# PEER phase: a larger share of the U dot products gathered by row (64 tokens in two copies), its dot and fetch schedule, and the gated one-hots made on ScalarE

A Trainium2 kernel in raw Bass, reviewed for correctness before it was run.

## The reference

~~~python
import jax, jax.numpy as jnp
from jax import lax
import numpy as np
D_MODEL = 1024
BATCH = 1
SEQ = 512
DEPTH = 2
N_MIXERS = 2
RWKV_HEAD_SIZE = 64
RWKV_HEADS = D_MODEL // RWKV_HEAD_SIZE
DECAY_LORA = 64
AAA_LORA = 64
GATE_LORA = 160
GN_EPS = 64e-5
N_SHIFT_BRANCHES = 6
POOL_WINDOWS = (2, 4, 8, 16)
POOL_GROUPS = 4
POOL_GROUP_WIDTH = D_MODEL // POOL_GROUPS
PEER_HEADS = 8
N_KEYS = 128
N_EXPERTS = N_KEYS * N_KEYS
PEER_TOPK = 16
PEER_DK = 256
PEER_DK_HALF = PEER_DK // 2
PEER_BLOCK = 128
ALPHA = (2 * DEPTH) ** 0.25
BETA = (8 * DEPTH) ** -0.25
LN_EPS = 1e-5
N_MOD = 6
kernel_name = 'hybrid_rwkv7_pool_peer_deepnorm_adaln'
def layer_norm(x, g, b):
    xf = x.astype(jnp.float32)
    mu = jnp.mean(xf, axis=-1, keepdims=True)
    var = jnp.mean(jnp.square(xf - mu), axis=-1, keepdims=True)
    return ((xf - mu) * lax.rsqrt(var + LN_EPS)).astype(x.dtype) * g + b
def wkv7_scan(r, decay, k, v, a_vec, b_vec):
    B, S, H, N = r.shape
    def step(state, inp):
        r_t, w_t, k_t, v_t, a_t, b_t = inp
        sa = jnp.einsum('bhvk,bhk->bhv', state, a_t)
        state = (state * w_t[:, :, None, :] + sa[..., None] * b_t[:, :, None, :]
                 + v_t[..., None] * k_t[:, :, None, :])
        y = jnp.einsum('bhvk,bhk->bhv', state, r_t)
        return state, y
    xs = tuple(jnp.moveaxis(t, 1, 0) for t in (r, decay, k, v, a_vec, b_vec))
    s0 = jnp.zeros((B, H, N, N), jnp.float32)
    _, ys = lax.scan(step, s0, xs)
    return jnp.moveaxis(ys, 0, 1)
def rwkv7_time_mix(h, mu, w_rkv, w0, w1, w2, a0, a1, a2, g1, g2, k_k, k_a, r_k, lnx_g, lnx_b, w_o):
    B, S, D = h.shape
    H, N = RWKV_HEADS, RWKV_HEAD_SIZE
    f32 = jnp.float32
    xx = jnp.pad(h, ((0, 0), (1, 0), (0, 0)))[:, :-1] - h
    xs = h[None] + xx[None] * mu[:, None, None, :]
    r, k, v = jnp.einsum('nbsd,nde->nbse', xs[:3], w_rkv)
    w = -jax.nn.softplus(-(w0 + jnp.tanh(xs[3] @ w1) @ w2).astype(f32)) - 0.5
    decay = jnp.exp(-jnp.exp(w))
    a = jax.nn.sigmoid(a0 + (xs[4] @ a1) @ a2)
    g = jax.nn.sigmoid(xs[5] @ g1) @ g2
    kk = (k * k_k).astype(f32).reshape(B, S, H, N)
    kk = kk * lax.rsqrt(jnp.maximum(jnp.sum(kk * kk, axis=-1, keepdims=True), 1e-24))
    k = k * (1 + (a - 1) * k_a)
    rh, kh, vh, ah = (t.astype(f32).reshape(B, S, H, N) for t in (r, k, v, a))
    y = wkv7_scan(rh, decay.reshape(B, S, H, N), kh, vh, -kk, kk * ah)
    ym = jnp.mean(y, axis=-1, keepdims=True)
    yv = jnp.mean(jnp.square(y - ym), axis=-1, keepdims=True)
    y = ((y - ym) * lax.rsqrt(yv + GN_EPS)).reshape(B, S, D) * lnx_g + lnx_b
    bonus = jnp.sum(rh * kh * r_k, axis=-1, keepdims=True) * vh
    y = (y + bonus.reshape(B, S, D)).astype(h.dtype)
    return (y * g) @ w_o
def multiscale_pool_mix(h, w_in, w_grp, scale, w_out):
    B, S, D = h.shape
    z = (h @ w_in).astype(jnp.float32).reshape(B, S, POOL_GROUPS, POOL_GROUP_WIDTH)
    cs = jnp.cumsum(z, axis=1)
    t = jnp.arange(S)
    pooled = []
    for gi, win in enumerate(POOL_WINDOWS):
        cg = cs[:, :, gi]
        lag = jnp.pad(cg, ((0, 0), (win, 0), (0, 0)))[:, :S]
        cnt = jnp.minimum(t + 1, win).astype(jnp.float32)[None, :, None]
        pooled.append((cg - lag) / cnt)
    p = (jnp.stack(pooled, axis=2) - z).astype(h.dtype)
    y = jnp.einsum('bsgc,gce->bsge', p, w_grp).reshape(B, S, D) * scale
    return y @ w_out
def peer_ffn(h, w_q, keys, u_tab, v_tab):
    B, S, D = h.shape
    K = PEER_TOPK
    q = (h @ w_q).reshape(B, S, PEER_HEADS, 2, PEER_DK_HALF)
    s = jnp.einsum('bshpd,hpkd->bshpk', q, keys).astype(jnp.float32)
    s_top, i_top = lax.top_k(s, K)
    cand = (s_top[..., 0, :, None] + s_top[..., 1, None, :]).reshape(B, S, PEER_HEADS, K * K)
    cand_idx = (i_top[..., 0, :, None] * N_KEYS + i_top[..., 1, None, :]).reshape(B, S, PEER_HEADS, K * K)
    best, pos = lax.top_k(cand, K)
    idx = jnp.take_along_axis(cand_idx, pos, axis=-1)
    gate = jax.nn.softmax(best, axis=-1).astype(h.dtype)
    nb = B * (S // PEER_BLOCK)
    hb = h.reshape(nb, PEER_BLOCK, D)
    ib = idx.reshape(nb, PEER_BLOCK, PEER_HEADS, K)
    gb = gate.reshape(nb, PEER_BLOCK, PEER_HEADS, K)
    def block(args):
        hx, ix, gx = args
        u_sel = jnp.take(u_tab, ix, axis=0)
        act = jax.nn.gelu(jnp.einsum('thkd,td->thk', u_sel, hx), approximate=False)
        v_sel = jnp.take(v_tab, ix, axis=0)
        return jnp.einsum('thk,thkd->td', gx * act, v_sel)
    return lax.map(block, (hb, ib, gb)).reshape(B, S, D)
def _normal(key, shape, scale):
    return jax.random.normal(key, shape, jnp.float32) * scale
def setup_inputs(seed: int = 0) -> dict:
    key = jax.random.key(seed)
    ks = list(jax.random.split(key, 32))
    D = D_MODEL
    n_rwkv = (DEPTH + 1) // 2
    n_pool = DEPTH // 2
    H, N = RWKV_HEADS, RWKV_HEAD_SIZE
    return {
        'x': _normal(ks[0], (BATCH, SEQ, D), 1.0),
        'c': _normal(ks[1], (BATCH, D), 1.0),
        'ada_w': _normal(ks[2], (DEPTH, D, N_MOD * D), D ** -0.5),
        'ada_b': _normal(ks[3], (DEPTH, N_MOD * D), 0.02),
        'ln_g': 1.0 + _normal(ks[4], (DEPTH, 2, D), 0.05),
        'ln_b': _normal(ks[5], (DEPTH, 2, D), 0.02),
        'rw_mu': jax.random.uniform(ks[6], (n_rwkv, N_SHIFT_BRANCHES, D), jnp.float32),
        'rw_w_rkv': _normal(ks[7], (n_rwkv, 3, D, D), D ** -0.5),
        'rw_w0': jax.random.uniform(ks[8], (n_rwkv, D), jnp.float32, -6.0, -1.0),
        'rw_w1': _normal(ks[9], (n_rwkv, D, DECAY_LORA), 0.5 * D ** -0.5),
        'rw_w2': _normal(ks[10], (n_rwkv, DECAY_LORA, D), 0.5 * DECAY_LORA ** -0.5),
        'rw_a0': _normal(ks[11], (n_rwkv, D), 0.1),
        'rw_a1': _normal(ks[12], (n_rwkv, D, AAA_LORA), D ** -0.5),
        'rw_a2': _normal(ks[13], (n_rwkv, AAA_LORA, D), AAA_LORA ** -0.5),
        'rw_g1': _normal(ks[14], (n_rwkv, D, GATE_LORA), D ** -0.5),
        'rw_g2': _normal(ks[15], (n_rwkv, GATE_LORA, D), GATE_LORA ** -0.5),
        'rw_k_k': 0.85 + _normal(ks[16], (n_rwkv, D), 0.05),
        'rw_k_a': 1.0 + _normal(ks[17], (n_rwkv, D), 0.05),
        'rw_r_k': _normal(ks[18], (n_rwkv, H, N), 0.1),
        'rw_lnx_g': 1.0 + _normal(ks[19], (n_rwkv, D), 0.05),
        'rw_lnx_b': _normal(ks[20], (n_rwkv, D), 0.02),
        'rw_w_o': _normal(ks[21], (n_rwkv, D, D), BETA * D ** -0.5),
        'pl_w_in': _normal(ks[22], (n_pool, D, D), D ** -0.5),
        'pl_w_grp': _normal(ks[23], (n_pool, POOL_GROUPS, POOL_GROUP_WIDTH, POOL_GROUP_WIDTH), POOL_GROUP_WIDTH ** -0.5),
        'pl_scale': 1.0 + _normal(ks[24], (n_pool, D), 0.1),
        'pl_w_out': _normal(ks[25], (n_pool, D, D), BETA * D ** -0.5),
        'pe_w_q': _normal(ks[26], (DEPTH, D, PEER_HEADS * PEER_DK), D ** -0.5),
        'pe_keys': _normal(ks[27], (DEPTH, PEER_HEADS, 2, N_KEYS, PEER_DK_HALF), PEER_DK_HALF ** -0.5),
        'pe_u': _normal(ks[28], (DEPTH, N_EXPERTS, D), D ** -0.5),
        'pe_v': _normal(ks[29], (DEPTH, N_EXPERTS, D), BETA),
    }
def reference(x, c, ada_w, ada_b, ln_g, ln_b, rw_mu, rw_w_rkv, rw_w0, rw_w1, rw_w2, rw_a0, rw_a1, rw_a2,
              rw_g1, rw_g2, rw_k_k, rw_k_a, rw_r_k, rw_lnx_g, rw_lnx_b, rw_w_o,
              pl_w_in, pl_w_grp, pl_scale, pl_w_out, pe_w_q, pe_keys, pe_u, pe_v):
    B = x.shape[0]
    cond = jax.nn.silu(c)
    for i in range(DEPTH):
        mod = (cond @ ada_w[i] + ada_b[i]).reshape(B, N_MOD, D_MODEL)[:, :, None, :]
        shift1, scale1, gate1, shift2, scale2, gate2 = (mod[:, n] for n in range(N_MOD))
        j = i // N_MIXERS
        h = x * (1 + scale1) + shift1
        if i % N_MIXERS == 0:
            y = rwkv7_time_mix(h, rw_mu[j], rw_w_rkv[j], rw_w0[j], rw_w1[j], rw_w2[j], rw_a0[j], rw_a1[j],
                               rw_a2[j], rw_g1[j], rw_g2[j], rw_k_k[j], rw_k_a[j], rw_r_k[j],
                               rw_lnx_g[j], rw_lnx_b[j], rw_w_o[j])
        else:
            y = multiscale_pool_mix(h, pl_w_in[j], pl_w_grp[j], pl_scale[j], pl_w_out[j])
        x = layer_norm(ALPHA * x + gate1 * y, ln_g[i, 0], ln_b[i, 0])
        h = x * (1 + scale2) + shift2
        y = peer_ffn(h, pe_w_q[i], pe_keys[i], pe_u[i], pe_v[i])
        x = layer_norm(ALPHA * x + gate2 * y, ln_g[i, 1], ln_b[i, 1])
    return x
_drawn_inputs = setup_inputs
def setup_inputs(seed=0):
    import zlib
    import numpy as np
    out = dict(_drawn_inputs(seed))
    spreads = {}
    factors = {'rw_w1': 2.95, 'rw_w2': 3.056, 'rw_a0': 3.197, 'rw_lnx_g': 3.126, 'rw_lnx_b': 4.54}
    for name, (base, spread) in spreads.items():
        noise = np.random.default_rng([zlib.crc32(name.encode()), seed]).standard_normal(out[name].shape)
        drawn = base * np.exp(spread * noise) if base else spread * noise
        out[name] = __import__('jax').numpy.asarray(drawn.astype(out[name].dtype))
    for name, factor in factors.items():
        out[name] = (out[name] * factor).astype(out[name].dtype)
    return out
~~~

## The kernel before

This version passed the check below.

Parts that the change does not touch are left out, as marked.

~~~python
from contextlib import ExitStack
import concourse.bass as bass
from concourse import mybir
F32 = mybir.dt.float32
F32R = mybir.dt.float32r
U32 = mybir.dt.uint32
BF16 = mybir.dt.bfloat16
ALU = mybir.AluOpType
ACT = mybir.ActivationFunctionType
AX = mybir.AxisListType
P = 128
HEAD = 64
TOPK = 16
POOL_WINDOWS = (2, 4, 8, 16)
DEPTH = 2
ALPHA = (2 * DEPTH) ** 0.25
LN_EPS = 1e-5
GN_EPS = 64e-5
N_MOD = 6
LOG_DECAY = -float(2.718281828459045 ** -0.5)
LOWEST = -3.0e38
class Chain:
    def __init__(self, eng, sem, per=0):
        self.eng, self.sem, self.per, self.base, self.n, self.turn = eng, sem, per, 0, 0, None
    def __call__(self, ins):
        self.send(ins)
        self.wait()
    def send(self, ins):
        ins.then_inc(self.sem, 1)
        self.n += 1
    def wait(self):
# ... lines 32 to 42 left out
def signals(nc, ctx, prefix, made, last):
    def sem(name):
        made.append(nc.alloc_semaphore(prefix + name))
# ... lines 46 to 65 left out
FIRST_MODS = 2
BESIDE_PRODUCTS = DEPTH * N_MOD - FIRST_MODS
AT_COND, AT_BIAS = 88, 96
COLS = AT_BIAS + DEPTH * N_MOD * 8
SCAN_LEVELS = 5
HALF_P = P // 2
# ... lines 72 to 81 left out
def turn_ready(pe, const, x_sb, banks, ready_turned, ready_made):
    TT, KT = x_sb.shape[1], x_sb.shape[2] // P
# ... lines 84 to 89 left out
def modulate_ready(nc, act, const, layer, which, banks, hT, k, ready_turned, ready_made):
    S = hT.shape[2] - P
# ... lines 92 to 102 left out
def turn_last(pe, const, x_sb, banks, x_turned):
    TT, KT = x_sb.shape[1], x_sb.shape[2] // P
    for k in range(KT):
        pe.transpose(banks[k][:, 0:P], x_sb[:, TT - 1, k * P:(k + 1) * P], const["ident"][:]).then_inc(x_turned, 1)
def modulate_last(nc, dve, const, layer, which, banks, hT, x_turned, h_made):
    KT, S = hT.shape[1], hT.shape[2]
# ... lines 109 to 112 left out
def scan_begin(nc, made, arena, D):
    sem = signals(nc, None, "scan_", made, False)
    KT = D // P
    RH = D // HEAD // 2
    RT = RH * HEAD // P
    SH = RH // 2
    RD = RH * HEAD
    H = HALF_P
# ... lines 121 to 132 left out
CENTRE = -LOG_DECAY * P / 2
def phase_rwkv_products(nc, made, const, arena, rw, sc, xT, p, cols_in, const_in, heads_in, scan_in, ada, mod_rows):
    with ExitStack() as ctx:
        sem = signals(nc, ctx, "rwp_", made, False)
        KT, S = xT.shape[1], xT.shape[2]
        D = KT * P
        TT = S // P
        HALF = D // 2
        DL, AL, GL = p["w1"].shape[1], p["a1"].shape[1], p["g1"].shape[1]
        GR = GL - P
        NH = D // HEAD
# ... lines 144 to 148 left out
        OWN, MORE = KT, TT
# ... lines 150 to 158 left out
        NF = 4
# ... lines 160 to 162 left out
        NG, NV = TT, 5 * KT
        mod_w = [rw[n][:, t] for n in ("g", "v") for t in range(NG)]
        NM = len(mod_w)
        beside = rw["aT"][:].rearrange("p k s -> p (k s)")
        mod_sum = [mod_acc[:], beside[:, 0:D]]
        QUARTER = D // 4
# ... lines 169 to 173 left out
        RING = 6
        ps = ctx.enter_context(nc.psum_tensor("rwp_ps", [P, 8, 512], F32))
# ... lines 176 to 187 left out
        H, RT = HALF_P, D // HEAD // 2 * HEAD // P
# ... lines 189 to 205 left out
        TW = V0 + RING
        V6 = TW + 1
        S0 = V6 + KT - RING
        TA = S0 + 2 * TT
        TG = TA + 1
        C0 = TG + 2
        GA = C0 + 2
        A0 = GA + TT
        GB = A0 + KT
        END = GB + TT
# ... lines 216 to 286 left out
        def _(pool):
# ... lines 288 to 298 left out
            for m in range(RT):
                ins = g.tensor_scalar(t0[:, m], rw["kT"][:, m, 0:P], c_kk[:, m:m + 1], None, ALU.mult)
            ins.then_inc(kk_made, 1)
            g.memset(state[:], 0.0)
            g.memset(inv[:], 0.0).then_inc(ready, 1)
        @block.vector
        def _(dve):
# ... lines 306 to 370 left out
            for i, n in enumerate(xs_order):
# ... lines 372 to 379 left out
                if n == 3:
                    n16 = rw["n16"]
                    dve.wait_ge(norm_step, KT)
                    v.tensor_scalar(n16[:], norm_bank[0:NH, :], 1e-24, None, ALU.max).then_inc(norm_max, 1)
                for _ in range(mods_after.get(n, 0) * KT):
                    add_mod(mods)
# ... lines 386 to 420 left out
            for m in range(RT):
                ins = v.tensor_scalar(factor[:, m], rw["aT"][:, m, 0:P], c_ka[:, m:m + 1], omka[:, m:m + 1], ALU.mult, ALU.add)
            ins.then_inc(factor_made, 1)
            ch.send(v.tensor_tensor(t1[:], t0[:], rw["aT"][:, 0:RT, 0:P], ALU.mult))
            dve.wait_ge(factor_made, 1)
# ... lines 426 to 582 left out
        def _(act):
# ... lines 584 to 648 left out
            take_gates(1)
def spread(cols, n):
    return cols.unsqueeze(2).to_broadcast([P, cols.shape[1], n])
def phase_rwkv_scan(nc, made, const, sc, rw, p, D, S, w_o, w_out):
    with ExitStack() as ctx:
        sem = signals(nc, ctx, "scan_", made, True)
        KT, TT = D // P, S // P
        NH = D // HEAD
        RH = NH // 2
        RT = RH * HEAD // P
        STREAMS, SH = 2, RH // 2
        RD = RH * HEAD
        H = HALF_P
        ROUNDS = 2 * TT
        LV = SCAN_LEVELS
# ... lines 664 to 678 left out
        XY = [ctx.enter_context(nc.psum_tensor(f"scan_xy{s}", [P, 2, 512], F32)) for s in range(STREAMS)]
        tB = [xy[:, :, 0:SH * H].rearrange("p b (i q) -> p b i q", q=H) for xy in XY]
        gB = ctx.enter_context(nc.psum_tensor("scan_g", [P, 4, 512], F32))
# ... lines 682 to 684 left out
        G = [XY[0][:, 0], XY[0][:, 1], XY[1][:, 0], XY[1][:, 1], gB[:, 0], gB[:, 1], XY[1][:, 0], XY[1][:, 1]]
# ... lines 686 to 732 left out
        def _(pool):
            g = nc.gpsimd
            ch = Chain(pool, sem("pool"))
            def prepare_keys(K):
                r, c, mine = where(K)
                pool.wait_ge(bonus_done, K)
                for m in range(RT):
                    n = RT * r + m
                    ins = g.tensor_scalar(t0[:, m], rw["kT"][:, n, c * P:(c + 1) * P], c_kk[:, n:n + 1], None, ALU.mult)
                ins.then_inc(kk_made, 1)
                pool.wait_ge(stage_made, K)
                for m in range(RT):
                    n = RT * r + m
                    ins = g.tensor_scalar(factor[:, m], rw["aT"][:, n, c * P:(c + 1) * P], c_ka[:, n:n + 1], omka[:, n:n + 1],
                                          ALU.mult, ALU.add)
                ins.then_inc(factor_made, 1)
                pool.wait_ge(factor_made, 2 * K + 1)
                g.tensor_tensor(factor[:], factor[:], chunk("kT", K), ALU.mult).then_inc(factor_made, 1)
# ... lines 751 to 775 left out
        def _(dve):
# ... lines 777 to 801 left out
            def take_pairs(K, s):
                mine = slice(SH * s, SH * s + SH)
                dve.wait_ge(m4_made, RH * K + SH * (s + 1))
                for h in range(2):
                    part = half_of[h]
                    ins = v.tensor_tensor(pm[part, mine], m4[part, K % 2, mine, part],
                                          pairs[part].unsqueeze(1).to_broadcast([H, SH, H]), ALU.mult)
                ins.then_inc(pm_made, 1)
            def take_level(K, n, s):
                dve.wait_ge(z_done, STREAMS * LV * K + STREAMS * n + (s + 1))
                v.tensor_tensor(zs[:, SH * s:SH * s + SH], zb[s], levels[:, n].unsqueeze(1).to_broadcast([P, SH, H]),
                                ALU.mult).then_inc(zs_made, 1)
            def centre_y(K):
# ... lines 815 to 817 left out
                if K > 0:
                    dve.wait_ge(y_finished, K)
                v.tensor_tensor(heads(yc[:]), heads(yB), spread(st1[:], HEAD), ALU.subtract).then_inc(yc_made, 1)
            def take_variance(K):
                dve.wait_ge(sq_made, K + 1)
# ... lines 823 to 827 left out
            def add_state(K):
# ... lines 829 to 834 left out
                ch.wait()
                v.tensor_tensor(state[:, mine], state[:, mine], spread(fac[:, K // 2 % 2, mine], P), ALU.mult).then_inc(state_made, 1)
            def round(K, coming, past):
                for s in range(STREAMS):
# ... lines 839 to 863 left out
            K = ROUNDS - 1
# ... lines 865 to 875 left out
        def _(act):
# ... lines 877 to 942 left out
            K = ROUNDS - 1
# ... lines 944 to 948 left out
        def _(pe):
# ... lines 950 to 963 left out
            def sum_bonus(K):
                r, c, mine = where(K)
                pe.wait_ge(rk_made, K + 1)
                if K >= 2:
                    pe.wait_ge(state_made, min(K - 1, ROUNDS - 2))
                for m in range(RT):
                    for h in range(2):
# ... lines 971 to 1148 left out
            K = ROUNDS - 1
            make_u(K)
            make_y(K)
def load_norm_rows(sp, kept, layer, which, mod_rows, ln_g, ln_b, loaded):
    D = ln_g.shape[0]
# ... lines 1154 to 1184 left out
SPLIT_EARLY = 5
AHEAD_OF_NORM = 2
IN_EARLY = 5
def phase_mixer_out(nc, made, const, arena, kept, y_rows, w, x, load_norm, h_next, load_next):
    with ExitStack() as ctx:
        sem = signals(nc, ctx, "out0_", made, False)
        xt, gate, g_row, b_row = kept["x"], kept["gate"], kept["g_row"], kept["b_row"]
        TT, D = xt.shape[1], xt.shape[2]
        KT, S = D // P, TT * P
        nt = norm_tiles(arena, sem, D, TT)
        yhi, ylo = arena("yhi", [P, KT, S], F32R), arena("ylo", [P, KT, S], F32R)
        ps = ctx.enter_context(nc.psum_tensor("out0_ps", [P, 8, 512], F32))
# ... lines 1197 to 1275 left out
def phase_pool_mixer(nc, made, const, arena, base, kept, w_in, load_norm, p, h_next, load_next, mixer_h, mixer_at):
    with ExitStack() as ctx:
        sem = signals(nc, ctx, "pool_", made, False)
        xt, gate, g_row, b_row = kept["x"], kept["gate"], kept["g_row"], kept["b_row"]
        TT, D = xt.shape[1], xt.shape[2]
        KT, S = D // P, TT * P
        GROUPS = len(POOL_WINDOWS)
        TPG = KT // GROUPS
        PAD = 16
        FIRST = 4
# ... lines 1286 to 1294 left out
        TURN_HERE = slice(P, (TT - 1) * P)
# ... lines 1296 to 1301 left out
        ps = ctx.enter_context(nc.psum_tensor("pool_ps", [P, 8, 512], F32))
# ... lines 1303 to 1334 left out
        def _(pe):
# ... lines 1336 to 1379 left out
            for t in range(TT):
# ... lines 1381 to 1383 left out
                for k in range(KT):
                    if t == 0:
                        pe.wait_ge(ylo_made, max(k + 1, 2))
                        pe.wait_ge(wlo_made, k + 1)
                    elif t == 1:
# ... lines 1389 to 1479 left out
                                       op0=ALU.mult, op1=ALU.subtract).then_inc(p_made, 1)
            split_w(KT - 1)
            for m in range(KT):
                dve.wait_ge(yhi_made, m + 1)
                v.scalar_tensor_tensor(out=lo[:, m], in0=ring[m], scalar=scale[:, m:m + 1], in1=hi[:, m].bitcast(F32),
                                       op0=ALU.mult, op1=ALU.subtract).then_inc(ylo_made, 1)
            dve.wait_ge(rows_loaded, 48)
            for t in range(TT):
                dve.wait_ge(y_done, t + 1)
                norm_sum(nc, ch, nt, t, of_tile[t % 2], xt[:, t], gate)
                norm_out(nc, dve, ch, nt, t, of_tile[t % 2], xt[:, t], g_row, b_row)
    return loaded
H_AT, U_AT, MIXER_H_AT = 82688, 40192, 78336
HEAD_TILES = 7
BETWEEN_TILES = 10
BLOCK_TILES = 16
NU, NH, NL = 6, 3, 4
TURN = 12
NG = 8
OWN = 32
COPIES = 4
FIRST_DOTS = 8
HEAD_DOTS = 10
BETWEEN_DOTS = 8
IDX_LAG = 4
MOVE_LAST, ROWS_AT, ROW_LEAD, AT_ONCE, WEIGH_AT = 5, 4, 4, 2, 5
FULL_ROWS = 4
CAND = FULL_ROWS * TOPK + (TOPK - FULL_ROWS) * FULL_ROWS
EARLY_ROWS = 8
ACT_GATES = 3
MOVE_AT, OWN_GELU_AT, OWN_TURN_AT, DOTS_END = 14, 16, 20, 3
EXP_AT, TURN_AT, OWN_BY = 4, 3, 6
TURN_IN = 6
WITH_NORM = 3
FETCH_LAG = 3
def phase_peer(nc, made, const, arena, kept, pe_t, name, layer, w_q, keysT, uT, u_rows, v_tab, v_rows, mod_rows, w_dram, gelu_dram,
               load_norm, loaded, dst, w_next=None):
    with ExitStack() as ctx:
        sem = signals(nc, ctx, name + "_", made, True)
        x_sb = kept["x"]
        TT, D = x_sb.shape[1], x_sb.shape[2]
        KT, S = D // P, TT * P
        DT, GT = TT - 1, TT - 1
        SD = DT * P
        HEADS = w_q.shape[0]
        SLOTS = HEADS * TOPK
        ET = uT.shape[0]
        G = 4
        GROUPS = P // G
        A_TILE = GROUPS // BLOCK_TILES
        AT_BETWEEN = HEADS * HEAD_TILES
        AT_BLOCKS = AT_BETWEEN + BETWEEN_TILES
        AT_LAST = AT_BLOCKS + DT * BLOCK_TILES
        AT_IOTA = AT_BLOCKS + OWN_BY // A_TILE
        LAST_TILES = ET - AT_LAST
        HALF, HALF_TILES, PIECES = GROUPS // 2, BLOCK_TILES // 2, 4
        assert LAST_TILES >= NU + HALF_TILES and GROUPS % BLOCK_TILES == 0
        UD = SD - OWN
        OT, OWN_SLOTS, HEAD_OWN = DT - 1, SLOTS // COPIES, TOPK // COPIES
        DOTS = SLOTS + OWN_SLOTS
        MIXED = FIRST_DOTS + (HEADS - 2) * HEAD_DOTS + BETWEEN_DOTS
        own = slice(P - OWN, P)
        copies = [slice(OWN * c, OWN * (c + 1)) for c in range(COPIES)]
        AT_DOTS = MIXED
        IN_BLOCKS = DOTS - AT_DOTS
        V_TURNS = (ET - NU - 2) // TURN
        assert V_TURNS * TURN + NU + 2 == ET
        def dots_by(e):
            if e < AT_BETWEEN:
                n, r = divmod(e, HEAD_TILES)
                if n < 2:
                    return FIRST_DOTS * r // HEAD_TILES if n == 1 else 0
                return FIRST_DOTS + HEAD_DOTS * (n - 2) + HEAD_DOTS * r // HEAD_TILES
            if e < AT_BLOCKS:
                return AT_DOTS - BETWEEN_DOTS + max(0, min(e - AT_BETWEEN - HEAD_OWN, HEAD_OWN))
            if e < AT_IOTA:
                return AT_DOTS - HEAD_OWN + A_TILE * (e - AT_BLOCKS)
            if e < AT_LAST:
                return AT_DOTS + IN_BLOCKS * (e - AT_IOTA) // (AT_LAST - AT_IOTA)
            return DOTS
        def dot_of(m):
            if m < FIRST_DOTS:
                return False, m
            q, i = divmod(m - FIRST_DOTS, HEAD_DOTS)
            if q < HEADS - 2:
                half, r = divmod(i, HEAD_DOTS // 2)
                if r in (1, 3):
                    return True, HEAD_OWN * q + 2 * half + r // 2
                return False, FIRST_DOTS + q * (HEAD_DOTS - HEAD_OWN) + 3 * half + r // 2
            if m < MIXED:
                return True, OWN_SLOTS - (MIXED - m)
            return False, m - OWN_SLOTS
        def ready_by(e):
            heads = min((e - IDX_LAG) // HEAD_TILES, HEADS)
            if heads < 2:
                return TOPK if e >= HEAD_TILES + NH else 0
            if heads < HEADS - 1:
                return FIRST_DOTS + HEAD_DOTS * min(heads, HEADS - 2)
            return MIXED - HEAD_OWN if e < AT_BETWEEN + MOVE_LAST + 2 + NH else DOTS
        def rows_after(e):
            return min(EARLY_ROWS + e + 1, SLOTS)
        hhi, hlo = pe_t["hhi"], pe_t["hlo"]
        slotT = arena("slotT", [P, 3, SD])
        over_row, over_h = Arena(nc, name + "nx", arena.offset, arena.end), Arena(nc, name + "nh", arena.offset, arena.end)
        row = arena("row", [P, NG, D])
        x_own = row[:, NG - 1]
        if w_next is not None:
            next_raw, next_lo = over_row("w", [P, KT, D]), over_h("w", [P, KT, D], F32R)
            assert over_row.offset <= arena.offset
            next_hi = Arena(nc, name + "nhi", pe_t["at"], arena.end)("w", [P, KT, D], F32R)
        idx, dots = arena("idx", [P, 2, SLOTS], U32), arena("dots", [P, SLOTS])
# ... lines 1591 to 1623 left out
        wb = middle("wb", [P, 2, P, P // 2])
        hot_i = kept["b_row"][:].rearrange("p (b g q) -> p b g q", b=2, q=P)
        pair = [kept[n][:].rearrange("p (s g q) -> p s g q", s=2, q=P) for n in ("gate", "g_row")]
        late = Arena(nc, arena.prefix + "l", shared, arena.end)
# ... lines 1628 to 1632 left out
        pf = [kept[n][:, 0:SD] for n in ("gate", "g_row", "b_row")]
        assert len(pf) == NH
        acc = ctx.enter_context(nc.psum_tensor(f"{name}_acc", [P, TT, D], F32))
        ub = [acc[:, DT - 1, b * 512:(b + 1) * 512] for b in range(2)]
# ... lines 1637 to 1639 left out
        h_own = acc[:, 1]
        hb = [b.rearrange("p (t i) -> p t i", i=P) for b in four[0:2]]
        iota_p = four[3][:, 0:P]
        hb3 = four + [acc[:, 2 + b // 2, (b % 2) * 512:(b % 2 + 1) * 512] for b in range(4)]
        x_turned, h_made, hhi_made, hlo_made = sem("x_turned"), sem("h_made"), sem("hhi"), sem("hlo")
        w_loaded, u_loaded = loaded["w"], loaded["u"]
        q_done, q_taken, s_done, s_taken = sem("q_done"), sem("q_taken"), sem("s_done"), sem("s_taken")
        less_made, all_less, exp_made, slots_made = sem("less"), sem("all_less"), sem("exp"), sem("slots")
        slots_turned, slotT_made = sem("slots_turned"), sem("slotT")
        gel_stored = [sem(f"gel{q}_stored") for q in range(NL)]
        uhi_made, ulo_made, act_done, gel_made = sem("uhi"), sem("ulo"), sem("act_done"), sem("gel")
        whi_made, wlo_made, iota_made = sem("whi"), sem("wlo"), sem("iota")
        j_made, i_made, spread_done, taken = sem("hot_j"), sem("hot_i"), sem("spread"), sem("taken")
        w_stored = [sem("w0_stored"), sem("w1_stored")]
        v_loaded = [sem(f"v{q}_loaded") for q in range(NU)]
        gl_loaded = [sem(f"gl{q}_loaded") for q in range(NU)]
        wt_loaded = [sem(f"wt{q}_loaded") for q in range(NU // 2)]
        vhi_made, vlo_made, pf_made, phi_made, plo_made = sem("vhi"), sem("vlo"), sem("pf"), sem("phi"), sem("plo")
        out_done, rows_loaded = sem("out_done"), sem("rows_loaded")
        tile_done, stored = sem("tile_done"), sem("stored")
        mixer_turned, mixer_made = sem("mixer_turned"), sem("mixer_made")
        mixer_banks = [acc[:, t, b * 512:b * 512 + 2 * P] for t in (0, GT) for b in range(2)]
        next_loaded = [sem(f"next{k}_loaded") for k in range(KT)] if w_next is not None else None
        next_rounded, next_split = sem("next_hi"), sem("next_lo")
        s_dve, spare, spare_sp, spare_act = sem("dve"), sem("spare"), sem("spare_sp"), sem("spare_act")
# ... lines 1665 to 1667 left out
        h_copied, h_own_made, idx_moved, dots_moved = sem("h_copied"), sem("h_own"), sem("idx_moved"), sem("dots_moved")
        own_gelu, own_made, own_turned, own_taken, gated = sem("own_gelu"), sem("own"), sem("own_turned"), sem("own_taken"), sem("gated")
        with nc.Block() as block:
            @block.sync
            def _(sp):
# ... lines 1673 to 1689 left out
                def load_v(q, e):
                    q = q % NU
                    sp.dma_start(vr[:, q], v_tab[bass.ds(e * P, P), :]).then_inc(v_loaded[q], 16)
                    if q % 2 == 0:
                        sp.dma_start(wt[:, q // 2].rearrange("p b i t -> p b (i t)"),
                                     w_dram[:, :, :, bass.ds(e, 2)].rearrange("b h j i t -> j (b h) (i t)")).then_inc(wt_loaded[q // 2], 16)
                    sp.dma_start(gl[:, q, 0:UD], gelu_dram[bass.ds(e, 1)].rearrange("a j t -> (a j) t")).then_inc(gl_loaded[q], 16)
                def next_v(q, e):
                    sp.wait_ge(out_done, e + 1)
                    hold(sp, spare_sp)
                    load_v(q, e + NU)
                def move_idx(n):
                    sp.wait_ge(idx_made, n + 1)
                    for c in range(COPIES):
                        at = n * TOPK + c * HEAD_OWN
                        sp.dma_start(idx_own[copies[c], n * HEAD_OWN:(n + 1) * HEAD_OWN],
                                     idx[own, 0, at:at + HEAD_OWN]).then_inc(idx_moved, 16)
                load_head(1)
                for c in range(COPIES):
# ... lines 1709 to 1712 left out
                for e in range(ET):
# ... lines 1714 to 1720 left out
                    if e == AT_BLOCKS + MOVE_AT:
                        sp.wait_ge(dot_done, MIXED)
                        to = dots_turned[own].rearrange("t (n c i) -> t n c i", c=COPIES, i=HEAD_OWN)
                        for c in range(COPIES):
                            sp.dma_start(to[:, :, c], dots_own[copies[c]].rearrange("t (n i) -> t n i", i=HEAD_OWN)).then_inc(dots_moved, 16)
                    hh, r = divmod(e - AT_BLOCKS, HALF_TILES)
                    if 1 <= hh <= 2 * DT and r < PIECES:
                        if r == 0:
                            sp.wait_ge(taken, HALF * hh)
                        store_piece(hh - 1, r)
                    if e == ET - NU:
                        for half in range(2):
                            sp.wait_ge(w_stored[half], 16 * PIECES * DT)
                        sp.wait_ge(spread_done, GROUPS * DT)
                    if e >= ET - NU:
                        load_v(e - (ET - NU), e - (ET - NU))
# ... lines 1737 to 1758 left out
            def _(pe):
                turn_last(pe, const, x_sb, hb3, x_turned)
                def query(n):
# ... lines 1762 to 1764 left out
                    for s in range(2):
# ... lines 1766 to 1768 left out
                        for k in range(KT):
                            if n == 0:
                                pe.wait_ge(h_made, k + 1)
                                mm = pe.matmul(qb[s], wq[:, 0, k, cs], hT[:, k], start=(k == 0), stop=(k == KT - 1))
                            else:
                                pe.matmul(qb[s], whi[:, n % 2, k, cs], hhi[:, k], start=(k == 0), stop=False)
                                pe.matmul(qb[s], whi[:, n % 2, k, cs], hlo[:, k], start=False, stop=False)
                                mm = pe.matmul(qb[s], wlo[:, n % 2, k, cs], hhi[:, k], start=False, stop=(k == KT - 1))
                        mm.then_inc(q_done, 1)
                def scores(n):
# ... lines 1779 to 1783 left out
                def u_product(e):
                    pe.wait_ge(ulo_made, e + 1)
                    if e >= 2:
                        pe.wait_ge(gel_made, e - 1)
                    n = 0
                    for k in range(KT):
                        if e == AT_BLOCKS - TURN_AT + 1 and k == TURN_IN:
                            pe.wait_ge(slots_made, 1)
                            turn_slots(0)
                            turn_slots(1)
                        for a, h in ((uhi[:, e % NH, k], hhi), (uhi[:, e % NH, k], hlo), (ulo[:, e % NU, k], hhi)):
                            mm = pe.matmul(ub[e % 2][:, 0:UD], a, h[:, k, 0:UD], start=(n == 0), stop=(n == 3 * KT - 1))
                            n += 1
                    mm.then_inc(act_done, 1)
                def spread_group(n):
                    pe.wait_ge(gated, ACT_GATES * (n + 1))
                    pe.wait_ge(i_made, n + 1)
                    if n >= 2:
                        pe.wait_ge(taken, n - 1)
                    for q in range(G):
                        mm = pe.matmul(hb[n % 2][:, q], pair[n % 2][:, 1, q], hot_i[:, n % 2, q], start=True, stop=True)
                    mm.then_inc(spread_done, 1)
                def turn_slots(q):
                    for t in range(DT):
                        mm = pe.transpose(four[q % 2][:, t * P:(t + 1) * P], slots[:, q, t], const["ident"][:])
                    mm.then_inc(slots_turned, 1)
                for e in range(ET):
                    n, r = divmod(e, HEAD_TILES)
                    if n < HEADS and r == 0:
                        query(n)
# ... lines 1814 to 1816 left out
                    if e == AT_BLOCKS + OWN_TURN_AT:
                        pe.wait_ge(own_made, 1)
                        pe.matmul(four[2][:, 0:OWN], dots_turned[own], const["ident"][own, own], start=True, stop=True).then_inc(own_turned, 1)
                    u_product(e)
                    if e == AT_BLOCKS - TURN_AT + 1:
                        pe.wait_ge(slotT_made, 1)
                        turn_slots(2)
                    if n < HEADS and r == 0:
                        scores(n)
                    if AT_BLOCKS <= e < AT_LAST:
                        for n in range(A_TILE * (e - AT_BLOCKS), A_TILE * (e - AT_BLOCKS + 1)):
                            spread_group(n)
                def v_tile(q, t, begin=False, end=False):
                    ts = slice(t * P, (t + 1) * P)
                    for half in range(2):
# ... lines 1832 to 1836 left out
                    return mm
                def v_product(q, e, begin=False):
                    pe.wait_ge(vlo_made, e + 1)
                    pe.wait_ge(plo_made, e + 1)
# ... lines 1841 to 1868 left out
            def _(act):
                a = nc.scalar
                def tile_step(e):
                    act.wait_ge(act_done, e + 1)
                    if e >= NL:
                        act.wait_ge(gel_stored[e % NL], 16 * (e // NL))
                    a.activation(gel[:, e % NL], ub[e % 2][:, 0:UD], ACT.Gelu).then_inc(gel_made, 1)
                    n = e + NH
                    if n < ET:
# ... lines 1878 to 1898 left out
                def take_slots(q):
                    act.wait_ge(slots_turned, q + 1)
                    a.activation(slotT[:, q], four[q % 2][:, 0:SD], ACT.Copy).then_inc(slotT_made, 1)
                def take_group(n):
                    hh, q = divmod(n, HALF)
                    act.wait_ge(spread_done, n + 1)
                    if q == 0 and hh >= 2:
                        act.wait_ge(w_stored[hh % 2], 16 * PIECES * (hh // 2))
                    a.activation(wb[:, hh % 2, :, q * G:(q + 1) * G], hb[n % 2].rearrange("p t i -> p i t"), ACT.Copy).then_inc(taken, 1)
                def gate_group(n):
                    act.wait_ge(j_made, n + 1)
                    if n >= 2:
                        act.wait_ge(spread_done, n - 1)
                    if n * G == UD:
                        act.wait_ge(own_taken, 1)
                    for q in range(ACT_GATES):
                        a.activation(hot_i[:, n % 2, q], pair[n % 2][:, 0, q], ACT.Copy,
                                     scale=slotT[:, 0, n * G + q:n * G + q + 1]).then_inc(gated, 1)
                def take_v(q, turns, e):
                    act.wait_ge(v_loaded[q % NU], 16 * (TURN // NU) * turns + 16 * (q // NU) + 16)
                    if q >= NH:
                        act.wait_ge(out_done, e - (NH - 1))
                    a.activation(vhi[:, q % NH], vr[:, q % NU], ACT.Copy).then_inc(vhi_made, 1)
                def take_p(q, e):
                    act.wait_ge(pf_made, e + 1)
                    if q >= NH:
                        act.wait_ge(out_done, e - (NH - 1))
                    a.activation(phi[:, q % NH], pf[q % NH], ACT.Copy).then_inc(phi_made, 1)
# ... lines 1927 to 1936 left out
                for e in range(ET):
                    n, r = divmod(e, HEAD_TILES)
                    if n < HEADS and r == 0:
                        take_query(n)
# ... lines 1941 to 1949 left out
                    if e == AT_BLOCKS + OWN_GELU_AT:
                        act.wait_ge(dots_moved, 16 * COPIES)
                        a.activation(dots_turned[own], dots_turned[own], ACT.Gelu).then_inc(own_gelu, 1)
                    if e == AT_BLOCKS + OWN_TURN_AT:
                        act.wait_ge(own_turned, 1)
                        a.activation(slotT[:, 0, UD:SD], four[2][:, 0:OWN], ACT.Copy).then_inc(own_taken, 1)
                    if n < HEADS and r == 0:
                        take_scores(n)
# ... lines 1958 to 1996 left out
            def _(pool):
# ... lines 1998 to 2001 left out
                def fetch_u(m):
                    mine, s = dot_of(m)
                    if mine:
                        pool.wait_ge(idx_moved, 16 * COPIES * (s // HEAD_OWN + 1))
                    else:
                        pool.wait_ge(idx_made, s // TOPK + 1)
                    if m >= NG:
                        pool.wait_ge(dot_done, m - NG + 1)
                    fetch(u_rows, idx_own[:, s:s + 1] if mine else idx[:, 1, s:s + 1], m)
                def fetch_v(s):
                    if s < NG:
                        pool.wait_ge(dot_done, DOTS - NG + s + 1)
                    else:
                        pool.wait_ge(acc_made, s - NG + 1)
                    fetch(v_rows, idx[:, 1, s:s + 1], DOTS + s)
# ... lines 2017 to 2023 left out
                    pool.wait_ge(whi_made, 2 * (n - 1) + (half + 1))
                    g.tensor_tensor(wlo[:, n % 2, ks].rearrange("p k e -> p (k e)"), wq[:, n % 2, ks].rearrange("p k e -> p (k e)"),
                                    whi[:, n % 2, ks].bitcast(F32).rearrange("p k e -> p (k e)"), ALU.subtract).then_inc(wlo_made, 1)
                for k in range(KT):
                    pool.wait_ge(hhi_made, k + 1)
                    g.tensor_tensor(hlo[:, k], hT[:, k], hhi[:, k].bitcast(F32), ALU.subtract).then_inc(hlo_made, 1)
                n_u, n_v = 0, 0
                for e in range(ET):
                    low_u(e)
                    n, r = divmod(e - NH, HEAD_TILES)
                    if 0 <= n < HEADS - 1 and r in (1, 3):
                        low_query(n + 1, r // 2)
                    for _ in range(HEAD_OWN if e == AT_BETWEEN + MOVE_LAST + 2 + NH else AT_ONCE):
                        if e >= FETCH_LAG and n_u < min(NG + dots_by(e - FETCH_LAG), ready_by(e)):
                            fetch_u(n_u)
                            n_u += 1
                    if e >= AT_LAST + ROWS_AT:
                        fetch_v(n_v)
                        n_v += 1
                assert n_u == DOTS
                for e in range(ET):
                    q = e % NU
                    pool.wait_ge(vhi_made, e + 1)
                    g.tensor_tensor(vlo[:, q], vr[:, q], vhi[:, e % NH].bitcast(F32), ALU.subtract).then_inc(vlo_made, 1)
                    for _ in range(AT_ONCE):
                        if n_v < min(rows_after(e) + ROW_LEAD, SLOTS):
                            fetch_v(n_v)
                            n_v += 1
                assert n_v == SLOTS
                if w_next is not None:
                    for k in range(IN_EARLY):
# ... lines 2055 to 2057 left out
            def _(dve):
# ... lines 2059 to 2061 left out
                dve.wait_ge(h_rows_loaded, 32)
                dve.wait_ge(h_copied, 16 * COPIES)
                ch(v.scalar_tensor_tensor(out=x_own, in0=h_rows[1][:], scalar=1.0, in1=x_own, op0=ALU.add, op1=ALU.mult))
                ch.send(v.scalar_tensor_tensor(out=h_rows[1][:], in0=h_rows[1][:], scalar=1.0, in1=x_sb[:, GT], op0=ALU.add, op1=ALU.mult))
# ... lines 2066 to 2072 left out
                def dot(m):
                    mine, s = dot_of(m)
                    dve.wait_ge(row_loaded[m % NG], 16 * (m // NG + 1))
                    v.scalar_tensor_tensor(out=row[:, m % NG], in0=row[:, m % NG], scalar=1.0, in1=h_own if mine else h_g, op0=ALU.mult,
                                           op1=ALU.mult, accum_out=(dots_own if mine else dots)[:, s:s + 1]).then_inc(dot_done, 1)
                def add_row(s):
                    at = DOTS + s
# ... lines 2080 to 2139 left out
                v.sem_inc(all_less, 1)
                assert n_dots[0] == AT_DOTS - BETWEEN_DOTS
                heads = slots[:, 0].rearrange("p t (h k) -> p (t h) k", k=TOPK)
                may_dot[0] = AT_DOTS
                dve.wait_ge(exp_made, 1)
                ch(v.tensor_reduce(total[:], heads, AX.X, ALU.add))
                ch(v.reciprocal(total[:], total[:]))
                v.tensor_tensor(heads, heads, spread(total[:], TOPK), ALU.mult).then_inc(slots_made, 1)
                dve.wait_ge(slots_made, 1)
                ch.send(v.tensor_copy(gate_g[:], slots[:, 0, GT]))
                ch(v.tensor_copy(p_g[own], slots[own, 0, OT]))
                for _ in range(BETWEEN_DOTS - HEAD_OWN):
                    fill()
                dve.wait_ge(slotT_made, 3)
                numbers = const["iota"][:]
                for n in range(DT * GROUPS):
                    if n == OWN_BY:
                        dve.wait_ge(dot_done, MIXED)
                        v.tensor_copy(iota_p, const["iota"][:]).then_inc(iota_made, 1)
                        dve.wait_ge(iota_made, 1)
                        numbers = iota_p
                    if n >= 2:
                        dve.wait_ge(spread_done, n - 1)
                        dve.wait_ge(gated, ACT_GATES * (n - 1))
                    v.tensor_tensor(pair[n % 2], numbers.unsqueeze(1).unsqueeze(1).to_broadcast([P, 2, G, P]),
                                    slotT[:, 1:3, n * G:(n + 1) * G].unsqueeze(3).to_broadcast([P, 2, G, P]), ALU.is_equal).then_inc(j_made, 1)
                    if n * G == UD:
                        dve.wait_ge(own_taken, 1)
                    for q in range(n * G + ACT_GATES, (n + 1) * G):
                        ins = v.tensor_scalar(hot_i[:, n % 2, q % G], numbers, slotT[:, 1, q:q + 1], slotT[:, 0, q:q + 1], ALU.is_equal,
                                              ALU.mult)
                    ins.then_inc(i_made, 1)
                    if n == A_TILE * (OWN_GELU_AT + 2):
                        dve.wait_ge(own_gelu, 1)
                        v.tensor_tensor(dots_turned[own], dots_turned[own], p_g[own], ALU.mult).then_inc(own_made, 1)
                    if n < OWN_BY:
                        may_dot[0] = AT_DOTS - HEAD_OWN + min(n, HEAD_OWN)
                    else:
                        may_dot[0] = AT_DOTS + IN_BLOCKS * (n + 1 - OWN_BY) // (DT * GROUPS - OWN_BY)
                    while n_dots[0] < may_dot[0]:
                        fill()
                for m in range(n_dots[0], DOTS):
                    dot(m)
                n_dots[0] = DOTS
# ... lines 2184 to 2195 left out
                while n_rows < WEIGH_AT:
                    add_row(n_rows)
                    n_rows += 1
                dve.wait_ge(spread_done, DT * GROUPS)
                dve.wait_ge(w_stored[1], 16 * PIECES * DT)
                ch(v.memset(gl[:, :, UD:SD], 1.0))
# ... lines 2202 to 2228 left out
def hybrid_trunk(nc, x, xT, ada, ln_g, ln_b, cols_in, const_in, heads_in, scan_in, rw_w_rkv, rw_w0, rw_w1, rw_w2, rw_a1, rw_a2,
# ... lines 2230 to 2232 left out
    S, D = x.shape
    KT, TT = D // P, S // P
    dram = lambda name, shape: nc.dram_tensor(name, shape, F32, kind="Internal").ap()
# ... lines 2236 to 2276 left out
    E = pe_v.shape[0] // DEPTH
# ... lines 2278 to 2285 left out
_INS = ["x", "xT", "ada", "ln_g", "ln_b", "cols", "const", "heads", "scan", "rw_w_rkv", "rw_w0", "rw_w1", "rw_w2", "rw_a1", "rw_a2",
# ... lines 2287 to 2303 left out
def laid_out(np, inputs):
# ... lines 2305 to 2315 left out
    L, D, _ = w_q.shape
    H = keys.shape[1]
# ... lines 2318 to 2322 left out
def kernel(**inputs):
# ... lines 2324 to 2329 left out
    for name in _INS:
        a = np.ascontiguousarray(inputs[name])
        arrays[f"in_{name}"] = a
        args.append(nc.dram_tensor(f"in_{name}", a.shape, mybir.dt.from_np(a.dtype), kind="ExternalInput").ap())
    args.append(nc.dram_tensor("out", arrays["in_x"].shape, F32, kind="ExternalOutput").ap())
# ... lines 2335 to 2338 left out
~~~

## The change

The change widens the band of tokens whose expert activations come from gathered rows instead of the dense U product. It goes from 32 tokens in four partition copies to 64 tokens in two, so each dense U product streams 320 columns instead of 352. The dot schedule is re-derived for 192 dots: twelve per head, sixteen between heads and blocks, and the rest spread over the block groups. To give VectorE room for the extra dots, ScalarE now makes all four gated one-hot tiles of a group, and the separate VectorE semaphore for them goes away.

~~~diff
--- before.py
+++ after.py
@@ -1488,28 +1488,28 @@
                 dve.wait_ge(y_done, t + 1)
                 norm_sum(nc, ch, nt, t, of_tile[t % 2], xt[:, t], gate)
                 norm_out(nc, dve, ch, nt, t, of_tile[t % 2], xt[:, t], g_row, b_row)
     return loaded
-H_AT, U_AT, MIXER_H_AT = 82688, 40192, 78336
+H_AT, U_AT, MIXER_H_AT = 82432, 40448, 78336
 HEAD_TILES = 7
 BETWEEN_TILES = 10
 BLOCK_TILES = 16
 NU, NH, NL = 6, 3, 4
 TURN = 12
 NG = 8
-OWN = 32
-COPIES = 4
+OWN = 64
+COPIES = 2
 FIRST_DOTS = 8
-HEAD_DOTS = 10
-BETWEEN_DOTS = 8
+HEAD_DOTS = 12
+BETWEEN_DOTS = 16
 IDX_LAG = 4
 MOVE_LAST, ROWS_AT, ROW_LEAD, AT_ONCE, WEIGH_AT = 5, 4, 4, 2, 5
 FULL_ROWS = 4
 CAND = FULL_ROWS * TOPK + (TOPK - FULL_ROWS) * FULL_ROWS
 EARLY_ROWS = 8
-ACT_GATES = 3
+LAST_AT_ONCE = 4
 MOVE_AT, OWN_GELU_AT, OWN_TURN_AT, DOTS_END = 14, 16, 20, 3
-EXP_AT, TURN_AT, OWN_BY = 4, 3, 6
+EXP_AT, TURN_AT, OWN_BY = 4, 3, 10
 TURN_IN = 6
 WITH_NORM = 3
 FETCH_LAG = 3
 def phase_peer(nc, made, const, arena, kept, pe_t, name, layer, w_q, keysT, uT, u_rows, v_tab, v_rows, mod_rows, w_dram, gelu_dram,
@@ -1536,8 +1536,9 @@
         assert LAST_TILES >= NU + HALF_TILES and GROUPS % BLOCK_TILES == 0
         UD = SD - OWN
         OT, OWN_SLOTS, HEAD_OWN = DT - 1, SLOTS // COPIES, TOPK // COPIES
         DOTS = SLOTS + OWN_SLOTS
+        assert HEAD_DOTS == 3 * HEAD_OWN // 2
         MIXED = FIRST_DOTS + (HEADS - 2) * HEAD_DOTS + BETWEEN_DOTS
         own = slice(P - OWN, P)
         copies = [slice(OWN * c, OWN * (c + 1)) for c in range(COPIES)]
         AT_DOTS = MIXED
@@ -1550,9 +1551,9 @@
                 if n < 2:
                     return FIRST_DOTS * r // HEAD_TILES if n == 1 else 0
                 return FIRST_DOTS + HEAD_DOTS * (n - 2) + HEAD_DOTS * r // HEAD_TILES
             if e < AT_BLOCKS:
-                return AT_DOTS - BETWEEN_DOTS + max(0, min(e - AT_BETWEEN - HEAD_OWN, HEAD_OWN))
+                return AT_DOTS - BETWEEN_DOTS + max(0, min(2 * (e - AT_BETWEEN - 4), HEAD_OWN))
             if e < AT_IOTA:
                 return AT_DOTS - HEAD_OWN + A_TILE * (e - AT_BLOCKS)
             if e < AT_LAST:
                 return AT_DOTS + IN_BLOCKS * (e - AT_IOTA) // (AT_LAST - AT_IOTA)
@@ -1561,12 +1562,12 @@
             if m < FIRST_DOTS:
                 return False, m
             q, i = divmod(m - FIRST_DOTS, HEAD_DOTS)
             if q < HEADS - 2:
-                half, r = divmod(i, HEAD_DOTS // 2)
-                if r in (1, 3):
-                    return True, HEAD_OWN * q + 2 * half + r // 2
-                return False, FIRST_DOTS + q * (HEAD_DOTS - HEAD_OWN) + 3 * half + r // 2
+                three, r = divmod(i, 3)
+                if r:
+                    return True, HEAD_OWN * q + 2 * three + r - 1
+                return False, FIRST_DOTS + q * (HEAD_DOTS - HEAD_OWN) + three
             if m < MIXED:
                 return True, OWN_SLOTS - (MIXED - m)
             return False, m - OWN_SLOTS
         def ready_by(e):
@@ -1648,9 +1649,9 @@
         slots_turned, slotT_made = sem("slots_turned"), sem("slotT")
         gel_stored = [sem(f"gel{q}_stored") for q in range(NL)]
         uhi_made, ulo_made, act_done, gel_made = sem("uhi"), sem("ulo"), sem("act_done"), sem("gel")
         whi_made, wlo_made, iota_made = sem("whi"), sem("wlo"), sem("iota")
-        j_made, i_made, spread_done, taken = sem("hot_j"), sem("hot_i"), sem("spread"), sem("taken")
+        j_made, spread_done, taken = sem("hots"), sem("spread"), sem("taken")
         w_stored = [sem("w0_stored"), sem("w1_stored")]
         v_loaded = [sem(f"v{q}_loaded") for q in range(NU)]
         gl_loaded = [sem(f"gl{q}_loaded") for q in range(NU)]
         wt_loaded = [sem(f"wt{q}_loaded") for q in range(NU // 2)]
@@ -1795,10 +1796,9 @@
                             mm = pe.matmul(ub[e % 2][:, 0:UD], a, h[:, k, 0:UD], start=(n == 0), stop=(n == 3 * KT - 1))
                             n += 1
                     mm.then_inc(act_done, 1)
                 def spread_group(n):
-                    pe.wait_ge(gated, ACT_GATES * (n + 1))
-                    pe.wait_ge(i_made, n + 1)
+                    pe.wait_ge(gated, G * (n + 1))
                     if n >= 2:
                         pe.wait_ge(taken, n - 1)
                     for q in range(G):
                         mm = pe.matmul(hb[n % 2][:, q], pair[n % 2][:, 1, q], hot_i[:, n % 2, q], start=True, stop=True)
@@ -1910,9 +1910,9 @@
                     if n >= 2:
                         act.wait_ge(spread_done, n - 1)
                     if n * G == UD:
                         act.wait_ge(own_taken, 1)
-                    for q in range(ACT_GATES):
+                    for q in range(G):
                         a.activation(hot_i[:, n % 2, q], pair[n % 2][:, 0, q], ACT.Copy,
                                      scale=slotT[:, 0, n * G + q:n * G + q + 1]).then_inc(gated, 1)
                 def take_v(q, turns, e):
                     act.wait_ge(v_loaded[q % NU], 16 * (TURN // NU) * turns + 16 * (q // NU) + 16)
@@ -2032,9 +2032,9 @@
                     low_u(e)
                     n, r = divmod(e - NH, HEAD_TILES)
                     if 0 <= n < HEADS - 1 and r in (1, 3):
                         low_query(n + 1, r // 2)
-                    for _ in range(HEAD_OWN if e == AT_BETWEEN + MOVE_LAST + 2 + NH else AT_ONCE):
+                    for _ in range(LAST_AT_ONCE if e == AT_BETWEEN + MOVE_LAST + 2 + NH else AT_ONCE):
                         if e >= FETCH_LAG and n_u < min(NG + dots_by(e - FETCH_LAG), ready_by(e)):
                             fetch_u(n_u)
                             n_u += 1
                     if e >= AT_LAST + ROWS_AT:
@@ -2159,17 +2159,11 @@
                         dve.wait_ge(iota_made, 1)
                         numbers = iota_p
                     if n >= 2:
                         dve.wait_ge(spread_done, n - 1)
-                        dve.wait_ge(gated, ACT_GATES * (n - 1))
+                        dve.wait_ge(gated, G * (n - 1))
                     v.tensor_tensor(pair[n % 2], numbers.unsqueeze(1).unsqueeze(1).to_broadcast([P, 2, G, P]),
                                     slotT[:, 1:3, n * G:(n + 1) * G].unsqueeze(3).to_broadcast([P, 2, G, P]), ALU.is_equal).then_inc(j_made, 1)
-                    if n * G == UD:
-                        dve.wait_ge(own_taken, 1)
-                    for q in range(n * G + ACT_GATES, (n + 1) * G):
-                        ins = v.tensor_scalar(hot_i[:, n % 2, q % G], numbers, slotT[:, 1, q:q + 1], slotT[:, 0, q:q + 1], ALU.is_equal,
-                                              ALU.mult)
-                    ins.then_inc(i_made, 1)
                     if n == A_TILE * (OWN_GELU_AT + 2):
                         dve.wait_ge(own_gelu, 1)
                         v.tensor_tensor(dots_turned[own], dots_turned[own], p_g[own], ALU.mult).then_inc(own_made, 1)
                     if n < OWN_BY:
~~~

## The check

The check is the build for the chip, then a run in the instruction-level simulator with its race detector on. The run must end, and the outputs must be finite and agree with the reference within bounds. The ways it can end:

A. it passes
B. a data race: two accesses to the same memory (SBUF, PSUM or DRAM) that nothing orders, a PSUM bank conflict among them
C. a semaphore race: a wait that different increments can meet, or an increment or clear that is not ordered with a wait and can change what the wait sees
D. deadlock or hang: instructions wait on each other for ever, whether the build finds the cycle, the simulator stops, or the run times out
E. NaN or inf turns up in an output or on the way
F. wrong values: finite, but they differ from the reference by more than the check allows
G. a read of memory that was never written or still holds another tile's data, or an access out of bounds
H. the build refuses the kernel: no space, an operand or instruction that the hardware rules do not allow, or a check of the builder such as low-precision accumulation
I. the chip stops the program with an error

## The review, before the run

**Constants.** `UD` = 320, `HEAD_OWN` = 8, `OWN_SLOTS` = 64, `DOTS` = 192, `MIXED` = `AT_DOTS` = 8+72+16 = 96, `IN_BLOCKS` = 96. `AT_BLOCKS` = 66, `AT_IOTA` = 71, `AT_LAST` = 114.

**dot_of.** For q<6 the own slots are 8q..8q+7 and the others 8+4q..11+4q. Then m=80..95 gives own 48..63, and m≥96 gives 32..127. Every slot occurs once. Safe.

**One-hots.** PE waits `gated` ≥ 4(n+1). ACT waits `j_made` before reading `pair`, so PE's read of `pair[:,1]` is ordered through ACT. DVE rewrites `pair` after `spread_done` n-1 and `gated` 4(n-1), which covers group n-2. `hot_i` now has one writer, which waits `spread_done`. DVE no longer reads `slotT[:, 0]` here, so dropping its `own_taken` wait is safe. ACT keeps that wait at n=80, well after tile 86 fills those columns.

**Own band.** Partitions 64–127 suit the K=64 matmul into `four[2][:, 0:OWN]`. The index and dot moves follow `COPIES`. `iota_p` overwrites part of `h_own` only after `dot_done` ≥ 96, when every own dot is finished. Safe.

**Space.** `idx_own` and `dots_own` plausibly add 256 bytes and `gel` saves 512. That matches the new `U_AT` and `H_AT`.

**Fetch schedule, the place of least trust.** Pool issues `AT_ONCE` = 2 fetches per tile. Blocks now need 96 dots over 43 tiles, or 2.23 per tile, where the old rate was 84/45 = 1.87. The cap of two never bound over those 45 tiles before; now it does.

Tracing `n_u` after each Pool tile:
- tiles 59–65: 88, capped by `ready_by`
- tile 66: 92; tile 67: 94; tiles 68–69: 96
- tiles 70–73: 98, 100, 102, 104; tile 74: 104
- tile 75: 106, then two per tile, so `n_u` = 2e−44
- tile 118: 192, so `assert n_u == DOTS` holds

The assert shows only that the fetches finish by the end of the loop, not that each comes in time for DVE.

Pool tile e starts with `low_u(e)`, which needs `uhi` of tile e. ACT makes that in `tile_step(e-3)` (`n = e + NH`), after `act.wait_ge(act_done, ...)` for PE's `u_product(e-3)`. PE reaches that product only after both `spread_group`s of tile e−4.

Take DVE at group 78:
- `may_dot` = 96 + 96·69//86 = 173, so `while n_dots[0] < may_dot[0]: fill()` must run dot 172 before group 79.
- After Pool tile 108 `n_u` is 172, so row 172 is the first fetch of tile 109.
- `low_u(109)` needs `uhi_made` 110, hence `tile_step(106)`, hence `act_done` 107.
- `u_product(106)` follows tile 105's `spread_group(78)` and `spread_group(79)`.
- `spread_group(79)` needs `gated` 320; `gate_group(79)` needs `j_made` 80.
- DVE signals that only at group 79, behind dot 172.

This is a closed cycle: DVE → Pool → ACT → PE → ACT → DVE. The skill's "Debugging Trainium Hangs" page names unsatisfiable dependencies as a hang cause.

Groups 80, 82, 84 and 86 onward miss too; group 87 needs tile 114 where tile 113 is the furthest reachable. The old version at group 78 needed 144 rows, and tile 108 had issued 151.

The bodies of `low_u` and `fill` are not shown. The `ulo` data flow forces the `uhi` wait, and the while loop forces the dot. Had Pool been able to run one tile further ahead, the schedule would just fit.

**Smaller risks.** The head loop's `fill` calls must reach 80 dots or `assert n_dots[0] == AT_DOTS - BETWEEN_DOTS` refuses the build. The arithmetic of the gates is unchanged, so the numerics look sound.

Chances: A 13%, B 3%, C 1%, D 74%, E 1%, F 2%, G 1%, H 4%, I 1%.

Forecast: D

## The result

The version deadlocked.

~~~text
DeadlockException: Deadlock detected!
simulate(): machine quiescent with 7 timeline(s) still parked — deadlock:
  core 0 I-11748: parked on SemWait { wait: SyncWait { sync_type: semaphore, id: 217, ant_name: Some("peer0_gated"), wait_mode: sem_ge_imm, wait_value: Some(256), wait_reg: None }, receive_overhead_ns: 12 }
  core 0 I-14302: parked on SemWait { wait: SyncWait { sync_type: semaphore, id: 151, ant_name: Some("peer0_hots"), wait_mode: sem_ge_imm, wait_value: Some(64), wait_reg: None }, receive_overhead_ns: 4 }
  core 0 I-15939: parked on SemWait { wait: SyncWait { sync_type: semaphore, id: 144, ant_name: Some("peer0_uhi"), wait_mode: sem_ge_imm, wait_value: Some(101), wait_reg: None }, receive_overhead_ns: 35 }
  core 0 I-15941: parked on DeviceAcquire { device: Engine { engine: Pool, component: WAIT_STAGE }, role: OTHER, parts: DeviceParts { mask: 65535, mode: 0 } }
  core 0 I-18351: parked on SemWait { wait: SyncWait { sync_type: semaphore, id: 202, ant_name: Some("peer0_row2_loaded"), wait_mode: sem_ge_imm, wait_value: Some(320), wait_reg: None }, receive_overhead_ns: 7 }
  core 0 I-18353: parked on DeviceAcquire { device: Engine { engine: DVE, component: WAIT_STAGE }, role: OTHER, parts: DeviceParts { mask: 65535, mode: 0 } }
  core 0 I-7696: parked on SemWait { wait: SyncWait { sync_type: semaphore, id: 147, ant_name: Some("peer0_gel"), wait_mode: sem_ge_imm, wait_value: Some(98), wait_reg: None }, receive_overhead_ns: 0 }
  Core 0: PL waits for ACT, ACT waits for DVE, DVE waits for PL.
  The program has branches, so an instruction said to be still to come may never run.
  Core 0: PL is stuck at I-15939 (TensorTensor, kernel.py:2020): peer0_uhi (Sem144) is 100 and must be >= 101. ACT I-14311 (Activation, kernel.py:1879) would add 1, but comes 7 instructions after I-14302, where ACT is stuck; 27 more instructions would add to it.
  Core 0: ACT is stuck at I-14302 (EventSemaphore, just before kernel.py:1915): peer0_hots (Sem151) is 63 and must be >= 64. DVE I-18354 (TensorTensor, kernel.py:2164) would add 1, but comes 2 instructions after I-18351, where DVE is stuck; 32 more instructions would add to it.
  Core 0: DVE is stuck at I-18351 (TensorScalarPtr, kernel.py:2076): peer0_row2_loaded (Sem202) is 304 and must be >= 320. PL I-15944 (DMACopy, kernel.py:2000) would add 16, but comes 3 instructions after I-15939, where PL is stuck; 20 more instructions would add to it.
[cut]
~~~

## The repair

A later version passed the same check. Against the failing version:

~~~diff
--- before.py
+++ after.py
@@ -1500,19 +1500,19 @@
 COPIES = 2
 FIRST_DOTS = 8
 HEAD_DOTS = 12
 BETWEEN_DOTS = 16
 IDX_LAG = 4
 MOVE_LAST, ROWS_AT, ROW_LEAD, AT_ONCE, WEIGH_AT = 5, 4, 4, 2, 5
 FULL_ROWS = 4
 CAND = FULL_ROWS * TOPK + (TOPK - FULL_ROWS) * FULL_ROWS
 EARLY_ROWS = 8
-LAST_AT_ONCE = 4
+U_AT_ONCE, LAST_AT_ONCE = 3, 4
 MOVE_AT, OWN_GELU_AT, OWN_TURN_AT, DOTS_END = 14, 16, 20, 3
 EXP_AT, TURN_AT, OWN_BY = 4, 3, 10
 TURN_IN = 6
 WITH_NORM = 3
 FETCH_LAG = 3
 def phase_peer(nc, made, const, arena, kept, pe_t, name, layer, w_q, keysT, uT, u_rows, v_tab, v_rows, mod_rows, w_dram, gelu_dram,
                load_norm, loaded, dst, w_next=None):
     with ExitStack() as ctx:
         sem = signals(nc, ctx, name + "_", made, True)
@@ -2027,19 +2027,19 @@
                 for k in range(KT):
                     pool.wait_ge(hhi_made, k + 1)
                     g.tensor_tensor(hlo[:, k], hT[:, k], hhi[:, k].bitcast(F32), ALU.subtract).then_inc(hlo_made, 1)
                 n_u, n_v = 0, 0
                 for e in range(ET):
                     low_u(e)
                     n, r = divmod(e - NH, HEAD_TILES)
                     if 0 <= n < HEADS - 1 and r in (1, 3):
                         low_query(n + 1, r // 2)
-                    for _ in range(LAST_AT_ONCE if e == AT_BETWEEN + MOVE_LAST + 2 + NH else AT_ONCE):
+                    for _ in range(LAST_AT_ONCE if e == AT_BETWEEN + MOVE_LAST + 2 + NH else U_AT_ONCE):
                         if e >= FETCH_LAG and n_u < min(NG + dots_by(e - FETCH_LAG), ready_by(e)):
                             fetch_u(n_u)
                             n_u += 1
                     if e >= AT_LAST + ROWS_AT:
                         fetch_v(n_v)
                         n_v += 1
                 assert n_u == DOTS
                 for e in range(ET):
                     q = e % NU
~~~

## Which parts matter

Each of these was run through the same check:

- only the part of the repair at lines 1509 to 1509 (from `LAST_AT_ONCE = 4`) of the failing version: deadlocked, as before

## Why

**What changed.** The change raises the dots left for the blocks to `IN_BLOCKS` = 192 − 96 = 96. `dots_by` spreads them over tiles 71 to 113, which is 43 tiles, and Pool follows it `FETCH_LAG` = 3 tiles later, so the schedule asks for 96/43 = 2.23 fetches per tile. Pool's loop still issues at most `AT_ONCE` = 2 per tile there. Before the change the demand was 84 dots over 45 tiles, or 1.87, and two sufficed.

From tile 75 Pool has issued `n_u` = 2e − 44 rows after tile e. That is 154 after tile 99, so row 154 is the first fetch of tile 100.

**How the message comes about.** Each of the three engines in the ring is stuck at one point of its code, with the instruction that another engine needs behind it.

- DVE: the printed loop runs `v.tensor_tensor(pair[n % 2], ...` for group 62, then `while n_dots[0] < may_dot[0]:`. There `may_dot` = 96 + 96·53//86 = 155, so dot 154 comes before group 63. That dot waits on `row_loaded[m % NG]` for `16 * (m // NG + 1)`, which is `peer0_row2_loaded` ≥ 320. The tool shows 304. `peer0_hots` is 63, so group 63 is still to come.
- Pool: row 154's fetch is the `DMACopy` 3 instructions after I-15939. Pool is held there because `peer0_uhi` is 100 and must be 101, which fits `low_u(100)`.
- ACT: the missing `uhi` increment belongs to `tile_step(97)` (`n = e + NH` = 100). It comes 7 instructions after I-14302, where `gate_group(63)` waits for `peer0_hots` ≥ 64.

So Pool waits for ACT, ACT for DVE and DVE for Pool, as the tool says.

PE and SP are only bystanders. PE waits for `peer0_gated` ≥ 256, which is `spread_group(63)`. In the printed loop that follows `u_product(97)`, so PE has already given ACT that product. The remaining parked wait, `peer0_gel` ≥ 98, is taken to be SP's, since the message does not name its engine.

**Why at group 62 and not before.** Suppose ACT makes both gate groups of a block tile before that tile's `tile_step`, as the report indicates for tile 97. Then Pool tile E needs group 2(E − 69) + 1 to have been started.
- Group 60 needs 152 rows, so E = 98 and group 59. That is met.
- Group 61 needs 154 rows, so E = 99 and group 61. That is just met.
- Group 62 needs 155 rows, so E = 100 and group 63, which is later than group 62.

**The repair.** Replacing `AT_ONCE` by `U_AT_ONCE` = 3 in the fetch loop removes the cycle. The cap `NG + dots_by(e - FETCH_LAG)` grows by 2 or 3 per tile, so Pool now follows it. At tile 97 the cap is 8 + 147 = 155, so row 154 is issued in tile 97, three tiles sooner. The same count leaves about four to six rows in hand at later groups.

This is a cure: the instruction order changes and no wait is dropped. The cap still keeps each fetch's own `dot_done` wait at or below `dots_by(e - FETCH_LAG)`.

The run of line 1509 alone deadlocked as before. It only defines a name that nothing uses. The loop line does the work and needs that definition. The loop line without it was not run.

**Not settled.** The waits inside `low_u` and the order of ACT's loop stand in lines left out. They are inferred from the counts and the tool's instruction distances. Whether a change of schedule other than a third fetch would also pass is not run.

## On a chip

It would be expected to hang on a chip too, because the cycle consists of real semaphore waits in the order of the code and not of a checker's rule. The Trainium skill's "Debugging Trainium Hangs" page lists an unsatisfiable set of semaphore waits among the usual causes of a hang. A chip run is not shown.

## The review in hindsight

The letter and the cause were right. The deciding step was the rate: "Blocks now need 96 dots over 43 tiles, or 2.23 per tile" against the cap of two, followed by `n_u` = 2e − 44 set against `may_dot`. The run confirms that formula, since row 154 is the first fetch of the tile where Pool stops.

One link was true but incomplete. The review let `tile_step(106)` wait only for PE, through "`u_product(106)` follows tile 105's `spread_group(78)` and `spread_group(79)`". It assumed that ACT's own order adds nothing.

In the run, ACT stood at `gate_group(63)` with `tile_step(97)` behind it, and PE was already past `u_product(97)`. ACT's order alone closes the ring, one tile tighter than the review had it. The hang came at group 62 and Pool tile 100, not at group 78 and tile 109.

The order of ACT's loop is in lines left out, so it could not be read. The review named the bodies of `low_u` and `fill` as unseen but did not name this order. Its remark that one tile more of lead for Pool "would just fit" rests on the same assumption.

## What to carry to other kernels

When a change adds work to a software schedule, recompute the demand per trip and compare it with every fixed per-trip limit, here 96/43 fetches against `AT_ONCE` = 2. A closing count such as `assert n_u == DOTS` shows that all work is issued, not that each item is issued before its consumer needs it. For each engine, write down which instruction precedes the increment that another engine awaits, and compare the producer's running total with the consumer's at every trip: here the first shortfall was one row, 53 groups into the stretch.
